# A change to a kernel

A Trainium2 kernel in Tile. Each change is traced through the code before it is run; then its result is given, and at the end why.

## The inputs

From the reference program:

~~~python
D_MODEL = 2048
BATCH = 1
SEQ = 512
DEPTH = 1
D_MIX = D_MODEL
D_LRU = D_MIX // 2
D_RWKV = D_MIX - D_LRU
LRU_HEADS = 4
LRU_HEAD_DIM = D_LRU // LRU_HEADS
CONV_WIDTH = 4
LRU_C = 8.0
RWKV_HEAD_DIM = 64
RWKV_HEADS = D_RWKV // RWKV_HEAD_DIM
W_LORA = 64
A_LORA = 64
G_LORA = 160
RWKV_PROJ_W = 3 * D_RWKV + W_LORA + A_LORA + G_LORA
IN_W = 2 * D_LRU + RWKV_PROJ_W
D_FF = -(-8 * D_MODEL // (3 * 256)) * 256
N_MOD = 6
RMS_EPS = 1e-6
GN_EPS = 64e-5
L2_EPS = 1e-12
kernel_name = "hybrid_rglru_rwkv7_adaln_layer"
_IN_SPLITS = [D_LRU, 2 * D_LRU]
_RWKV_SPLITS = [int(s) for s in np.cumsum([D_RWKV, D_RWKV, D_RWKV, W_LORA, A_LORA])]
_first_inputs = setup_inputs
~~~

The reference program's inputs, by name, type and shape:

~~~text
x: float32 [1, 512, 2048]
c: float32 [1, 2048]
w_ada: float32 [1, 2048, 12288]
b_ada: float32 [1, 12288]
norm_mix_g: float32 [1, 2048]
w_in: float32 [1, 2048, 5408]
conv_w: float32 [1, 4, 1024]
conv_b: float32 [1, 1024]
lru_wa: float32 [1, 4, 256, 256]
lru_ba: float32 [1, 1024]
lru_wx: float32 [1, 4, 256, 256]
lru_bx: float32 [1, 1024]
lru_lambda: float32 [1, 1024]
rwkv_mu: float32 [1, 3360]
rwkv_w0: float32 [1, 1024]
rwkv_w2: float32 [1, 64, 1024]
rwkv_a0: float32 [1, 1024]
rwkv_a2: float32 [1, 64, 1024]
rwkv_g2: float32 [1, 160, 1024]
rwkv_k_k: float32 [1, 1024]
rwkv_k_a: float32 [1, 1024]
rwkv_r_k: float32 [1, 16, 64]
rwkv_ln_g: float32 [1, 1024]
rwkv_ln_b: float32 [1, 1024]
w_out: float32 [1, 2048, 2048]
norm_ffn_g: float32 [1, 2048]
w_gu: float32 [1, 2048, 11264]
w_down: float32 [1, 5632, 2048]
final_norm_g: float32 [2048]
~~~

## The kernel

This version passes the check below. Parts that the changes do not touch are left out, as marked.

~~~python
from contextlib import ExitStack
import numpy as np
import concourse.bass as bass
import concourse.tile as tile
from concourse import mybir
F32 = mybir.dt.float32
BF16 = mybir.dt.bfloat16
F32R = mybir.dt.float32r
AF = mybir.ActivationFunctionType
ALU = mybir.AluOpType
AX = mybir.AxisListType
PSUM = bass.MemoryType.PSUM
DRAM = bass.MemoryType.DRAM
P = 128
S = 512
D = 2048
KT = D // P
D_LRU = 1024
D_FF = 5632
FT = D_FF // P
NPAIR = 8
NCH = 8
C = 64
# ... lines 24 to 55 left out
def _constants():
# ... lines 57 to 66 left out
    con[:, _COFF["xinit"]:][:, :P] = (
        np.arange(32)[None, :, None] == 8 * np.arange(4)[None, None, :] + r).reshape(P, P)
# ... lines 69 to 72 left out
class Layer:
    def __init__(self, ctx, tc, ins, out):
        self.ctx, self.tc, self.nc, self.i, self.out = ctx, tc, tc.nc, ins, out
    def vec(self, name, j=0):
        o = _VOFF[name] + j
        return self.vecs[:, o:o + 1]
# ... lines 79 to 81 left out
    def ps(self, tag):
        return self.psum.tile([P, S], F32, tag=tag, name=f"ps_{tag}", bufs=self.psb[tag])
    def split_into(self, hi, lo, src):
        nc = self.nc
        nc.scalar.copy(out=hi, in_=src)
        nc.vector.tensor_tensor(out=lo, in0=src, in1=hi.bitcast(F32), op=ALU.subtract)
    def open_weights(self, ctx, name, cols, raw, split):
        self.wp = ctx.enter_context(self.tc.tile_pool(name=name, bufs=2))
        self.wc, self.wb = cols, (raw, split)
    def load_split(self, src, n):
        raw = self.wp.tile([P, self.wc], F32, tag="raw", name="wraw", bufs=self.wb[0])
        self.nc.sync.dma_start(out=raw[:, :n], in_=src)
        hi = self.wp.tile([P, self.wc], F32R, tag="whi", name="whi", bufs=self.wb[1])
        lo = self.wp.tile([P, self.wc], F32R, tag="wlo", name="wlo", bufs=self.wb[1])
        with self.tc.high_priority():
            self.split_into(hi[:, :n], lo[:, :n], raw[:, :n])
        return hi, lo
    def mm3(self, ps, w, x, start, stop):
        mm = self.nc.tensor.matmul
        mm(ps, lhsT=w[0], rhs=x[0], start=start, stop=False)
        mm(ps, lhsT=w[0], rhs=x[1], start=False, stop=False)
        self.pe = mm(ps, lhsT=w[1], rhs=x[0], start=False, stop=stop).ins
    def gemm_steps(self, ps, src, acts):
        nk = len(acts)
        kp = self.wc // P
        for k0 in range(0, nk, kp):
            kn = min(kp, nk - k0)
            hi, lo = self.load_split(src[:, k0 * P:(k0 + kn) * P], kn * P)
            for k in range(kn):
                sl = slice(k * P, (k + 1) * P)
                self.mm3(ps, (hi[:, sl], lo[:, sl]), acts[k0 + k], k0 + k == 0, k0 + k == nk - 1)
                yield
    def gemm(self, *args):
        for _ in self.gemm_steps(*args):
            pass
    def weave(self, streams, filler):
        t = 0.0
        live = [[g, 0.0, None] for g in streams]
        fcond = None
        while live:
            for st in live:
                if st[1] <= t and (st[2] is None or st[2]()):
                    try:
                        with self.tc.issue_after(self.pe):
                            dur, lat, st[2] = next(st[0])
                        t += dur
                        st[1] = t + lat
                    except StopIteration:
                        live.remove(st)
                    break
            else:
                if filler is not None and (fcond is None or fcond()):
                    try:
                        fcond = next(filler)
                        t += 0.65
                    except StopIteration:
                        filler = None
                else:
                    t = min(st[1] for st in live if st[2] is None or st[2]())
    def mod_pair(self, j):
# ... lines 142 to 149 left out
        nc.vector.tensor_tensor(out=self.mod[:, j:j + 17:16], in0=part, in1=self.vecs[:, o:o + 17:16],
                                op=ALU.add)
    def mod_steps(self, js, pool, tags):
        nc = self.nc
        n = len(js)
        part = self.small.tile([P, n, 4], F32, tag="adaparts", name="adaparts", bufs=1)
        for h in range(4):
            sl = slice(h * S, (h + 1) * S)
            cb = pool.tile([P, S], F32, tag=tags[0], name="cbq", bufs=tags[1])
            nc.sync.dma_start(out=cb, in_=self.csilu[:, sl].to_broadcast([P, S]))
            for m, j in enumerate(js):
                t = pool.tile([P, S], F32, tag=tags[2], name="adaq", bufs=tags[3])
                nc.sync.dma_start(out=t, in_=self.i["w_ada"][j, :, sl])
                nc.vector.scalar_tensor_tensor(out=t, in0=t, scalar=1.0, in1=cb, op0=ALU.mult,
                                               op1=ALU.mult, accum_out=part[:, m, h:h + 1])
                yield
        dst = self.mod[:, js[0]:js[0] + n]
        nc.vector.tensor_reduce(out=dst, in_=part, op=ALU.add, axis=AX.X)
        o = _VOFF["b_ada"] + js[0]
        nc.vector.tensor_tensor(out=dst, in0=dst, in1=self.vecs[:, o:o + n], op=ALU.add)
    def mod_cols(self, *args):
        for _ in self.mod_steps(*args):
            pass
    def mod_scale(self, col, sc, g):
        self.nc.vector.scalar_tensor_tensor(
            out=col, in0=self.mod[:, sc:sc + 1], scalar=1.0, in1=g, op0=ALU.add, op1=ALU.mult)
    def square(self, acc, x, k, pool):
        if k == 0:
            self.nc.scalar.activation(out=acc, in_=x, func=AF.Square)
        else:
            t = pool.tile([P, S], F32, tag="ft", name="sqt", bufs=2)
            self.nc.scalar.activation(out=t, in_=x, func=AF.Square)
            self.nc.vector.tensor_tensor(out=acc, in0=acc, in1=t, op=ALU.add)
    def norm(self, acc, tag):
        nc = self.nc
        ps = self.ps(tag)
        for j in range(4):
            nc.tensor.matmul(ps[:, j:j + 1], lhsT=acc[:, j * P:(j + 1) * P], rhs=self.ones[:, 0:1],
                             start=True, stop=True)
        t = self.small.tile([P, 4], F32, tag="rstd", name="rstd", bufs=1)
        nc.scalar.activation(out=t, in_=ps[:, 0:4], func=AF.Sqrt, scale=1.0 / D, bias=self.eps[:, 0:1])
        nc.vector.reciprocal(out=t, in_=t)
        ps = self.ps(tag)
        for j in range(4):
            sl = slice(j * P, (j + 1) * P)
            nc.vector.tensor_scalar(out=acc[:, sl], in0=self.con("ident"), scalar1=t[:, j:j + 1],
# ... lines 196 to 220 stand in the diff
        self.y = [None] * 16
        self.ydram = [self.dram.tile([P, S], F32, name=f"y{j}") for j in range(16)]
        self.cons = self.const.tile([P, NCON], F32, name="cons")
        self.vecs = self.const.tile([P, NVEC], F32, name="vecs")
        self.mod = self.const.tile([P, 96], F32, name="mod")
        self.cols = self.const.tile([P, 32], F32, name="cols")
        self.eps = self.const.tile([P, 2], F32, name="eps")
        self.ones = self.const.tile([P, P], F32, name="ones")
        nc.gpsimd.memset(self.ones, 1.0)
        nc.gpsimd.memset(self.eps[:, 0:1], RMS_EPS)
        nc.gpsimd.memset(self.eps[:, 1:2], GN_EPS)
        self.after_project = None
        self.mixing()
        self.channel()
    def open_ada(self, ctx):
        self.ada = ctx.enter_context(self.tc.tile_pool(name="ada", bufs=2))
        self.cbc = self.ada.tile([P, D], F32, name="cbc", tag="cbc", bufs=1)
    def load_c(self):
# ... lines 239 to 241 left out
        for j in range(4):
            sl = slice(j * S, (j + 1) * S)
            ps = self.ps("mm")
            nc.tensor.matmul(ps, lhsT=self.ones[0:1, :], rhs=row[:, sl], start=True, stop=True)
            nc.scalar.activation(out=self.cbc[:, sl], in_=ps, func=AF.Silu)
    def mixing(self):
        nc, tc, i = self.nc, self.tc, self.i
        rctx = self.ctx.enter_context(ExitStack())
        self.mix_setup(rctx)
        with ExitStack() as ctx:
            self.open_ada(ctx)
            with tc.tile_pool(name="xs", bufs=1) as xs:
                self.rpool = xs
                xt = [xs.tile([P, S], F32, name=f"x{k}") for k in range(KT)]
                acc = xs.tile([P, S], F32, name="sqacc")
                for k in range(KT):
                    nc.sync.dma_start(out=xt[k], in_=i["x"][:, k])
                    self.square(acc, xt[k], k, xs)
# ... lines 260 to 264 left out
                nc.vector.tensor_scalar(out=self.omm, in0=self.vecs[:, o:o + 27], scalar1=-1.0, scalar2=1.0,
                                        op0=ALU.mult, op1=ALU.add)
                rstd = acc
                nc.scalar.copy(out=rstd, in_=self.norm(acc, "mm"))
                self.h = []
                ps7 = [self.ps(t) for t in ("mm", "mm", "gr", "gr", "st", "ch", "ch")]
                more = [i["w_in2"][0]] + [i["w_in1"][m] for m in range(3)]
                part = [xs.tile([P, S], F32, name=f"part{e}") for e in range(4)]
                def quarter(e, q, tag="y"):
# ... lines 274 to 276 left out
                    hi, lo = self.load_split(more[e][:, q * S:(q + 1) * S], S)
                    for k in range(4):
                        sl = slice(k * P, (k + 1) * P)
                        self.mm3(ps, (hi[:, sl], lo[:, sl]), self.h[4 * q + k], q + k == 0, k == 3)
                    if q < 3:
                        nc.scalar.copy(out=part[e], in_=ps)
                    return ps
                for k in range(KT):
                    self.mod_pair(k)
                    if k == 5:
# ... lines 287 to 293 stand in the diff
                        for m in range(n):
                            sl = slice(m * P, (m + 1) * P)
                            self.mm3(ps7[4 * z + m], (hi[:, sl], lo[:, sl]), self.h[k], k == 0, k == KT - 1)
                    if k % 4 == 3 and k < KT - 1:
                        for e in range(4):
                            quarter(e, k // 4)
                for m in range(3):
                    self.lora_act(m, ps7[m], xs)
                kvr = [self.mix(ps7[3 + m], m, 0) for m in range(3)]
                u1 = quarter(0, 3)
                kvr1 = [self.mix(quarter(1 + m, 3, "mm"), m, 1) for m in range(3)]
# ... lines 305 to 308 left out
    def rwkv_weave(self, kvr0, kvr1, u0):
# ... lines 310 to 312 left out
        self.done = {"main": 0, "built": 0, "inv": 0, "chunks": 0, "out": 0, "gate": 0}
        done = self.done
        def kvr(pr):
            new = []
            for m in range(3):
                ps = self.ps("mm")
                yield from self.gemm_steps(ps, i["w_in1"][3 * pr - 3 + m], self.h)
                if done["built"] < 2 * (pr - 1):
                    yield lambda: done["built"] >= 2 * (pr - 1)
                new.append(self.mix(ps, m, pr))
            self.kvr.append(new)
        def filler():
            for _ in self.lru_conv(0, u0):
                pass
            yield from self.lru_gelu(0, self.rw, ("t4", "t5", 1))
            yield from self.lru_gates(0)
            self.lru_out(0)
            for pr in range(2, NPAIR):
                j = pr // 2
                if pr % 2 == 0:
                    yield from self.lru_conv(j)
                    yield from kvr(pr)
                    yield from self.lru_gates(j)
                else:
                    yield from kvr(pr)
# ... lines 338 to 344 stand in the diff
            yield from self.project(self.ya, 1, "mm")
        def mods():
            for j in range(32, 64 + 4, 16):
                for _ in self.mod_steps(range(j, min(j + 16, 64 + 4)), self.rw, ("cbq", 1, "adaq", 2)):
                    yield 0, MODLAT[j // 16 - 2], None
                done["gate"] = 1
        def mains():
            for pr in range(NPAIR):
                yield 0, 0, lambda: done["built"] >= 2 * pr and len(self.kvr) > pr and done["out"] >= pr - 1
                yield from self.rwkv_main(pr)
        def halves(hf):
            for pr in range(NPAIR):
                yield 0, 0, lambda: (done["main"] > pr and done["built"] == 2 * pr + hf
                                     and done["chunks"] >= NCH * (pr - 1) + 4 * hf + 4)
                yield from self.rwkv_half(pr, hf)
        def chains():
            for pr in range(NPAIR):
                yield 0, 0, lambda: done["inv"] > 2 * pr
                yield from self.rwkv_chain(pr)
        self.filler = filler()
        self.weave([chains(), halves(0), halves(1), mains(), mods()], self.filler)
    def load_y(self, k, pool, fp=None):
        t = self.y[k]
        if t is None:
            if fp is None:
                t = self.wp.tile([P, self.wc], F32, tag="raw", name="yraw", bufs=self.wb[0])[:, :S]
# ... lines 371 to 378 stand in the diff
        for m in range(KT):
            p = self.ps(tags[m % len(tags)])
            yield from self.gemm_steps(p, self.i["w_out"][half, m], ys)
            self.nc.vector.scalar_tensor_tensor(
                out=self.x1[m], in0=p, scalar=self.mod[:, 32 + m:33 + m], in1=self.x1[m],
                op0=ALU.mult, op1=ALU.add)
            if self.after_project is not None:
                self.after_project(m)
    def mix_setup(self, ctx):
        nc = self.nc
        self.mx = ctx.enter_context(self.tc.tile_pool(name="mix", bufs=1))
# ... lines 390 to 394 left out
    def shift_mix(self, ps, mu, j, tag, pool=None):
        nc = self.nc
        t = (pool or self.mx).tile([P, S], F32, tag=tag, name=f"mix_{tag}", bufs=2)
        muc = self.vec(mu, j)
        o = _VOFF[mu] + j - _VOFF["mu_lora"]
        nc.scalar.activation(out=t, in_=ps, func=AF.Identity, scale=self.omm[:, o:o + 1])
        nc.vector.scalar_tensor_tensor(out=t[:, 1:], in0=ps[:, :S - 1], scalar=muc, in1=t[:, 1:],
                                       op0=ALU.mult, op1=ALU.add)
        return t
    def rwkv_setup(self, ctx):
        nc, tc = self.nc, self.tc
        self.rw = ctx.enter_context(tc.tile_pool(name="rw", bufs=1))
# ... lines 407 to 412 left out
        for nm in ("b", "k", "a", "bt", "v", "xt"):
# ... lines 414 to 417 left out
    def lora_act(self, m, ps, pool):
        nc = self.nc
        t = self.shift_mix(ps, "mu_lora", m, "ft", pool)
# ... lines 421 to 423 left out
        mv = pool.tile([P, S], F32, tag="lo", name="lora_mv", bufs=1)
        if m == 0:
            wr, ar = slice(0, 64), slice(64, 128)
            nc.scalar.activation(out=t[wr], in_=t[wr], func=AF.Tanh)
            moves = [(self.lw, wr, ar, 1), (self.la, ar, wr, 1)]
        else:
            nc.scalar.activation(out=t, in_=t, func=AF.Sigmoid)
            nc.scalar.copy(out=self.ls[0:32], in_=t[0:32])
            g = slice(96, 128)
            moves = [(self.ls, g, slice(32, 64), 0), (self.ls, g, slice(64, 96), 1)]
        for d, src, dst, low in moves:
            if d is not self.ls or not low:
                nc.scalar.copy(out=d[src], in_=t[src])
            if low:
                nc.vector.tensor_tensor(out=t[src], in0=t[src], in1=d[src].bitcast(F32), op=ALU.subtract)
            nc.sync.dma_start(out=mv[dst], in_=t[src])
            nc.scalar.copy(out=d[dst], in_=mv[dst])
    def full(self, tag, bufs=1):
        return self.rw.tile([P, S], F32, tag=tag, name=f"rw_{tag}", bufs=bufs)
    def rwkv_main(self, pr):
        nc, rw, full = self.nc, self.rw, self.full
        mm = nc.tensor.matmul
        tt, stt = nc.vector.tensor_tensor, nc.vector.scalar_tensor_tensor
        k, v, r = self.kvr[pr]
        raw = full("t3")[:, :256]
        nc.sync.dma_start(out=raw, in_=self.i["lora_w"][pr][:, :256])
        whi, wlo = (rw.tile([P, 256], F32R, tag="lw" + n, name="rw_lw" + n) for n in "hl")
        self.split_into(whi, wlo, raw)
        yield 0, 3.5, None
        def lora(ps, j, x):
            rows, cols = slice(64 * j, 64 * j + 64), slice(j * P, j * P + P)
            mm(ps, lhsT=whi[:, cols], rhs=x, start=True, stop=False)
            mm(ps, lhsT=wlo[rows, cols], rhs=x[rows], start=False, stop=True)
        ps = self.ps("st")
        lora(ps, 0, self.lw)
        sg = full("t1")
        nc.scalar.activation(out=sg, in_=ps, func=AF.Sigmoid, bias=self.vec("rwkv_w0", pr))
        ps = self.ps("gr")
        lora(ps, 1, self.la)
        a = full("a")
        nc.scalar.activation(out=a, in_=ps, func=AF.Sigmoid, bias=self.vec("rwkv_a0", pr))
        yield 0.86, LM1, None
        cum = full("t2")
        nc.vector.tensor_tensor_scan(out=cum, data0=self.keep, data1=sg, initial=0.0,
                                     op0=ALU.mult, op1=ALU.add)
# ... lines 469 to 477 left out
        nc.scalar.activation(out=kk, in_=k, func=AF.Identity, scale=self.vec("rwkv_k_k", pr))
        sq = full("t1")
        nc.scalar.activation(out=sq, in_=kk, func=AF.Square)
        ps = self.ps("st")
        mm(ps, lhsT=self.con("bones"), rhs=sq, start=True, stop=True)
        ss = full("t2")
# ... lines 484 to 487 left out
        stt(out=q, in0=q, scalar=-0.5, in1=ss, op0=ALU.mult, op1=ALU.mult)
        stt(out=kk, in0=q, scalar=1.5, in1=kk, op0=ALU.add, op1=ALU.mult)
        tt(out=kk, in0=kk, in1=rn, op=ALU.mult)
        ka1 = full("t1")
        nc.vector.tensor_scalar(out=ka1, in0=a, scalar1=-1.0, scalar2=self.vec("rwkv_k_a", pr),
                                op0=ALU.add, op1=ALU.mult)
        stt(out=k, in0=ka1, scalar=1.0, in1=k, op0=ALU.add, op1=ALU.mult)
        rk = full("t2")
        stt(out=rk, in0=r, scalar=self.vec("rwkv_r_k", pr), in1=k, op0=ALU.mult, op1=ALU.mult)
        yield 0.85, LM2, None
        ps = self.ps("st")
        mm(ps, lhsT=self.con("bones"), rhs=rk, start=True, stop=True)
        bv = full("bv", 2)
        tt(out=bv, in0=v, in1=ps, op=ALU.mult)
        tt(out=a, in0=a, in1=kk, op=ALU.mult)
        self.pairs.append((k, v, r, kk, a, pb, pi, pcs, bv, []))
        self.done["main"] += 1
        yield 0.85, LM3, None
    def rwkv_half(self, pr, hf):
        nc, rw = self.nc, self.rw
        mm = nc.tensor.matmul
        tt, stt = nc.vector.tensor_tensor, nc.vector.scalar_tensor_tensor
# ... lines 510 to 515 left out
        stt(out=ar[:, :, :C], in0=pb[:, 4 * hf:4 * hf + 4, :C], scalar=-1.0, in1=half(kk, hf),
            op0=ALU.mult, op1=ALU.mult)
        tt(out=ar[:, :, C:], in0=pb[:, 4 * hf:4 * hf + 4, 1:], in1=half(r, hf), op=ALU.mult)
        for g in range(2):
            rows, cols = slice(g * C, g * C + C), slice(g * C, g * C + C)
# ... lines 521 to 525 left out
        pv = self.ps("st").rearrange("p (c x) -> p c x", x=P)
# ... lines 527 to 531 left out
        for g in range(2):
            rows, cols = slice(g * C, g * C + C), slice(g * C, g * C + C)
            nc.scalar.copy(out=bvv[rows, :, cols], in_=pv[rows, :, :C])
        ps = self.ps("gr")
# ... lines 536 to 539 left out
        tt(out=gb, in0=pv, in1=gm.unsqueeze(1).to_broadcast([P, 4, P]), op=ALU.mult)
# ... lines 541 to 543 left out
        stt(out=d, in0=gb[:, :, 32:64], scalar=self.m01[:, 1:2], in1=d, op0=ALU.mult, op1=ALU.add)
        ps = self.ps("gr")
# ... lines 546 to 548 left out
        for g in range(2):
            rows, cols = slice(g * C, g * C + C), slice(g * C, g * C + C)
# ... lines 551 to 553 left out
        tt(out=rkt, in0=pv[:, :, C:], in1=gm[:, C:].unsqueeze(1).to_broadcast([P, 4, C]), op=ALU.mult)
# ... lines 555 to 557 left out
            ps = self.ps("st")
# ... lines 559 to 569 left out
    def rwkv_chain(self, pr):
        nc, rw, full = self.nc, self.rw, self.full
        mm = nc.tensor.matmul
        tt, stt = nc.vector.tensor_tensor, nc.vector.scalar_tensor_tensor
        pcs, bv, parts = self.pairs[pr][-3:]
        lw = self.i["lora_w"][pr]
        def small(tag, bufs=2):
# ... lines 577 to 580 left out
        raw = small("w", 1)
        nc.sync.dma_start(out=raw, in_=lw[:, 256:384])
        nc.scalar.copy(out=ws, in_=raw)
        tt(out=ws[32:64], in0=raw[32:64], in1=ws[32:64].bitcast(F32), op=ALU.subtract)
        yps = self.ps("y")
        sbd = None
        for c in range(NCH):
# ... lines 588 to 591 left out
            ba, bt, bvv, xt = (self.bd[n][hf][:, cc] for n in ("a", "bt", "v", "xt"))
            ps = self.ps("ch")[:, :P]
# ... lines 594 to 599 left out
            ps = self.ps("ch")[:, :P]
# ... lines 601 to 606 left out
                ps = self.ps("ch")[:, :P]
# ... lines 608 to 628 left out
        ps = self.ps("ch")
        mm(ps, lhsT=self.con("bones"), rhs=q, start=True, stop=True)
# ... lines 631 to 634 left out
        stt(out=q, in0=ps, scalar=self.eps[:, 1:2], in1=q, op0=ALU.add, op1=ALU.mult)
        nc.vector.tensor_scalar(out=q, in0=q, scalar1=-0.5, scalar2=1.5, op0=ALU.mult, op1=ALU.add)
        stt(out=y, in0=yps, scalar=self.vec("rwkv_ln_g", pr), in1=rn, op0=ALU.mult, op1=ALU.mult)
        tt(out=y, in0=y, in1=q, op=ALU.mult)
        stt(out=y, in0=y, scalar=self.vec("rwkv_ln_b", pr), in1=bv, op0=ALU.add, op1=ALU.add)
        ps = self.ps("ch")
        mm(ps, lhsT=wg, rhs=self.lg, start=True, stop=False)
        mm(ps, lhsT=ws, rhs=self.ls, start=False, stop=True)
        tt(out=y, in0=y, in1=ps, op=ALU.mult)
# ... lines 644 to 646 left out
    def inverse(self, hf, dg, gb):
        nc, rw = self.nc, self.rw
        mm = nc.tensor.matmul
        tt = nc.vector.tensor_tensor
        at = rw.tile([P, 32, 32], F32, tag=f"at{hf}", name="rw_at")
# ... lines 652 to 656 left out
        for s in range(31):
# ... lines 658 to 660 left out
            tt(out=x[:, s + 1:, :j], in0=x[:, s + 1:, :j], in1=pr[:, :n, :j], op=ALU.add)
        xn = rw.tile([P, 32, 4], F32, tag=f"at{hf}", name="rw_xn")
# ... lines 663 to 666 left out
        xt = self.bd["xt"][hf]
        for g in range(4):
            rows = slice(g * 32, g * 32 + 32)
            nc.gpsimd.tensor_scalar(out=xt[rows, :, rows], in0=xs[rows], scalar1=1.0,
                                    scalar2=None, op0=ALU.mult)
        yield 0, INVLAT, None
        ps = self.ps("gr").rearrange("p (c x) -> p c x", x=P)
        for c in range(4):
            for g in range(2):
                q0, q1 = slice(g * C, g * C + 32), slice(g * C + 32, g * C + C)
                mm(ps[q1, c, :32], lhsT=gb[q0, c, 32:C], rhs=xn[q0, :, c], start=True, stop=True)
        rt = rw.tile([P, 4, 32], F32, tag=f"x{hf}", name="rw_rt")
        for g in range(2):
            q1 = slice(g * C + 32, g * C + C)
            nc.scalar.copy(out=rt[q1], in_=ps[q1, :, :32])
        yield 0.43, HOP, None
        ps = self.ps("gr").rearrange("p (c x) -> p c x", x=P)
        for c in range(4):
            for g in range(2):
                q0, q1 = slice(g * C, g * C + 32), slice(g * C + 32, g * C + C)
                mm(ps[q0, c, :32], lhsT=rt[q1, c, :], rhs=xs[q1, c, :], start=True, stop=True)
        for g in range(2):
            q0, q1 = slice(g * C, g * C + 32), slice(g * C + 32, g * C + C)
            nc.scalar.copy(out=xt[q0, :, q1], in_=ps[q0, :, :32])
        yield 0.43, 1.4, None
        self.done["inv"] += 1
    def lru_setup(self, ctx):
        nc = self.nc
        self.lp = ctx.enter_context(self.tc.tile_pool(name="lru", bufs=2))
# ... lines 696 to 699 left out
        ts, tt = nc.vector.tensor_scalar, nc.vector.tensor_tensor
        ts(out=n, in0=lam, scalar1=-1.0, scalar2=None, op0=ALU.mult)
        tt(out=e, in0=lam, in1=n, op=ALU.min)
        nc.scalar.activation(out=e, in_=e, func=AF.Exp)
        ts(out=d, in0=e, scalar1=2.0, scalar2=None, op0=ALU.add)
        nc.vector.reciprocal(out=d, in_=d)
        tt(out=z, in0=e, in1=d, op=ALU.mult)
        tt(out=q, in0=z, in1=z, op=ALU.mult)
        nterm = 9
        ts(out=s, in0=q, scalar1=2.0 / (2 * nterm - 1), scalar2=2.0 / (2 * nterm - 3),
           op0=ALU.mult, op1=ALU.add)
        for j in range(nterm - 3, -1, -1):
            tt(out=s, in0=s, in1=q, op=ALU.mult)
            ts(out=s, in0=s, scalar1=2.0 / (2 * j + 1), scalar2=None, op0=ALU.add)
        tt(out=s, in0=s, in1=z, op=ALU.mult)
        ts(out=n, in0=n, scalar1=0.0, scalar2=None, op0=ALU.max)
        tt(out=s, in0=s, in1=n, op=ALU.add)
# ... lines 717 to 719 left out
    def lru_conv(self, j, pss=None):
        nc, lp = self.nc, self.lp
        stt = nc.vector.scalar_tensor_tensor
        act = nc.scalar.activation
        us, uh = self.lru_u = [], []
        for m in range(2):
# ... lines 726 to 728 left out
            else:
                ps = self.ps("mm")
                yield from self.gemm_steps(ps, self.i["w_in2"][4 * j + m - 1], self.h)
            u = lp.tile([P, S], F32, tag="u", name="lru_u", bufs=2)
            act(out=u, in_=ps, func=AF.Identity, scale=self.vec("conv_w", 4 * ct + 3),
                bias=self.vec("conv_b", ct))
            for d in (1, 2, 3):
                stt(out=u[:, d:], in0=ps[:, :S - d], scalar=self.vec("conv_w", 4 * ct + 3 - d),
                    in1=u[:, d:], op0=ALU.mult, op1=ALU.add)
            hi = lp.tile([P, S], F32R, tag="uhi", name="lru_uhi", bufs=2)
            lo = lp.tile([P, S], F32R, tag="ulo", name="lru_ulo", bufs=2)
            self.split_into(hi, lo, u)
            us.append(u)
            uh.append((hi, lo))
    def lru_gates(self, j):
        nc, lp = self.nc, self.lp
        tt, stt = nc.vector.tensor_tensor, nc.vector.scalar_tensor_tensor
# ... lines 746 to 749 left out
        for m in range(2):
            ct = 2 * j + m
            for g in range(2):
                ps = self.ps("mm")
                for k in range(2):
                    sl = slice(k * 256 + m * P, k * 256 + (m + 1) * P)
                    self.mm3(ps, (wg[g][0][:, sl], wg[g][1][:, sl]), uh[k], k == 0, k == 1)
                    yield
                t = lp.tile([P, S], F32, tag=f"g{g}", name=f"lru_g{g}", bufs=2 - g)
                act(out=t, in_=ps, func=AF.Sigmoid, bias=self.vec(("lru_ba", "lru_bx")[g], ct))
                g2[g].append(t)
        self.lru_y = g2[0]
        for m in range(2):
# ... lines 763 to 768 left out
            stt(out=th, in0=r, scalar=1.0, in1=th, op0=ALU.add, op1=ALU.mult)
            act(out=th, in_=th, func=AF.Sqrt)
            nc.gpsimd.memset(th[:, 0:1], 1.0)
            tt(out=ig, in0=ig, in1=us[m], op=ALU.mult)
            tt(out=ig, in0=ig, in1=th, op=ALU.mult)
            nc.vector.tensor_tensor_scan(out=r, data0=a, data1=ig, initial=0.0, op0=ALU.mult, op1=ALU.add)
    def lru_gelu(self, j, pool, tags):
        self.lru_g = []
        for m in range(2):
            ps = self.ps("mm")
            yield from self.gemm_steps(ps, self.i["w_in2"][4 * j + m + 1], self.h)
            t = pool.tile([P, S], F32, tag=tags[m], name="lru_ge", bufs=tags[2])
            self.nc.scalar.activation(out=t, in_=ps, func=AF.Gelu_apprx_tanh)
            self.lru_g.append(t)
    def lru_out(self, j):
        nc = self.nc
        for m in range(2):
            r = self.lru_y[m]
            nc.vector.tensor_tensor(out=r, in0=r, in1=self.lru_g[m], op=ALU.mult)
            if j < 3:
                nc.sync.dma_start(out=self.ydram[2 * j + m], in_=r)
            else:
# ... lines 791 to 857 stand in the diff
def _pack(inp):
    a = {n: np.asarray(v) for n, v in inp.items()}
    col = lambda v: np.ascontiguousarray(np.asarray(v).reshape(-1, P).T)
    o = {}
    o["x"] = np.ascontiguousarray(a["x"][0].T.reshape(KT, P, S).transpose(1, 0, 2))
    o["c"] = np.ascontiguousarray(a["c"])
    o["w_ada"] = np.ascontiguousarray(a["w_ada"][0].T).reshape(96, P, D)
    w = a["w_in"][0]
    lru, gate, rwkv = w[:, :1024], w[:, 1024:2048], w[:, 2048:]
    rr, kk, vv = rwkv[:, :1024], rwkv[:, 1024:2048], rwkv[:, 2048:3072]
    lo = rwkv[:, 3072:]
    tile_of = lambda m, j: m[:, j * P:(j + 1) * P]
    first = [lo[:, 0:128], lo[:, 128:256], lo[:, 160:288]] + [tile_of(m, 0) for m in (kk, vv, rr)] + [
        tile_of(lru, 0)]
    o["w_in0"] = np.ascontiguousarray(np.concatenate(first, axis=1).reshape(KT, P, 896))
    o["w_in1"] = _tiles(np.concatenate([tile_of(m, j) for j in range(1, 8) for m in (kk, vv, rr)], axis=1))
    o["w_in2"] = _tiles(np.concatenate(
        [tile_of(m, 2 * j + z) for j in range(4) for m in (lru, gate) for z in range(2)][1:], axis=1))
    lw = np.stack([a["lru_wa"][0], a["lru_wx"][0]], axis=1)
    o["lru_w"] = np.ascontiguousarray(lw.reshape(4, 2, 2, P, 256).transpose(0, 1, 3, 2, 4)).reshape(4, 2, P, 512)
    z = np.zeros((4, P, 1024), np.float32)
    for h in range(2):
        z[0, 64 * h:64 * h + 64] = a["rwkv_w2"][0]
        z[1, 64 * h:64 * h + 64] = a["rwkv_a2"][0]
    for h in range(1, 4):
        z[2, 32 * h:32 * h + 32] = a["rwkv_g2"][0][128:]
    z[3] = a["rwkv_g2"][0][:128]
    o["lora_w"] = np.ascontiguousarray(z.reshape(4, P, 8, P).transpose(2, 1, 0, 3)).reshape(8, P, 512)
    wo = a["w_out"][0]
    o["w_out"] = np.stack([_tiles(wo[1024:]), _tiles(wo[:1024])])
# ... lines 888 to 895 stand in the diff
    v["conv_w"] = np.ascontiguousarray(a["conv_w"][0].T.reshape(8, P, 4).transpose(0, 2, 1))
    ml = mu[3072:]
    v["mu_lora"] = np.concatenate([ml[0:128], ml[128:256], ml[160:288]])
    v["mu_r"], v["mu_k"], v["mu_v"] = mu[:1024], mu[1024:2048], mu[2048:3072]
    o["vecs"] = np.ascontiguousarray(np.concatenate([col(v[n]) for n, _ in _VEC], axis=1))
    o["cons"] = _constants()
    return o
def kernel(**inputs):
    import concourse.bacc as bacc
    from concourse.bass_utils import run_bass_kernel_spmd
    arrays = _pack(inputs)
    nc = bacc.Bacc("TRN2", target_bir_lowering=False, num_devices=1)
    ins = {n: nc.dram_tensor(f"in_{n}", a.shape, F32, kind="ExternalInput").ap() for n, a in arrays.items()}
    out = nc.dram_tensor("out_y", (P, KT, S), F32, kind="ExternalOutput").ap()
    with tile.TileContext(nc) as tc, ExitStack() as ctx:
        Layer(ctx, tc, ins, out).run()
    r = run_bass_kernel_spmd(nc, [{f"in_{n}": a for n, a in arrays.items()}], core_ids=[0])
    y = np.asarray(r.results[0]["out_y"]).reshape(P, KT, S)
    return np.ascontiguousarray(y.transpose(1, 0, 2).reshape(D, S).T).reshape(1, S, D)
~~~

## The check

Each version is built for the chip and then run in the instruction-level simulator with its race detector on. The run must end, and the outputs must be finite and agree with the reference within bounds. A version can fail by a data race, a semaphore race, a deadlock, NaN or inf, wrong values, a read of memory that it has not written, or a refusal by the build. The simulator fills memory that was never written with NaN and refuses most reads of bytes that still belong to an earlier tile. Tile gives a tile its slot at its first write; tiles of one tag take their slots in the order in which the code first writes them, while other ready work may be reordered; a deadlock over slots is found when the kernel is built.

## Change 1, to the kernel above

~~~diff
--- before.py
+++ after.py
@@ -196,25 +196,28 @@
                                     scalar2=None, op0=ALU.mult)
             nc.tensor.matmul(ps[:, sl], lhsT=self.ones, rhs=acc[:, sl], start=True, stop=True)
         return ps
-    def modulate(self, x, col, rstd, sh, lo=None):
+    def quad_view(self, k, name, dtype):
+        if k % 4 == 0:
+            self.quad[name] = self.big.tile([P, 4, S], dtype, tag="h", name=name)
+        return self.quad[name][:, k % 4]
+    def modulate(self, k, x, col, rstd, sh):
         nc = self.nc
         t = self.rpool.tile([P, S], F32, tag="ft", name="modt", bufs=2)
         nc.vector.scalar_tensor_tensor(out=t, in0=x, scalar=col, in1=rstd, op0=ALU.mult, op1=ALU.mult)
-        hi = self.big.tile([P, S], F32R, tag="h", name="hhi")
-        if lo is None:
-            lo = self.big.tile([P, S], F32R, tag="h", name="hlo")
+        hi, lo = self.quad_view(k, "hhi", F32R), self.quad_view(k, "hlo", F32R)
         nc.scalar.activation(out=hi, in_=t, func=AF.Identity, bias=sh)
-        self.last = nc.vector.scalar_tensor_tensor(out=lo, in0=t, scalar=sh, in1=hi.bitcast(F32),
-                                                   op0=ALU.add, op1=ALU.subtract).ins
+        nc.vector.scalar_tensor_tensor(out=lo, in0=t, scalar=sh, in1=hi.bitcast(F32),
+                                       op0=ALU.add, op1=ALU.subtract)
         return hi, lo
     def run(self):
         nc, tc, ctx = self.nc, self.tc, self.ctx
         i = self.i
         self.const = ctx.enter_context(tc.tile_pool(name="const", bufs=1))
         self.small = ctx.enter_context(tc.tile_pool(name="small", bufs=2))
-        self.big = ctx.enter_context(tc.tile_pool(name="big", bufs=32))
-        self.open_weights(ctx, "wm", 512, 3, 3)
-        self.wm = self.wp
+        self.big = ctx.enter_context(tc.tile_pool(name="big", bufs=8))
+        self.quad = {}
+        self.wmctx = ExitStack()
+        self.open_weights(self.wmctx, "wm", 512, 3, 3)
         self.psum = ctx.enter_context(tc.tile_pool(name="psum", bufs=1, space=PSUM))
         self.dram = ctx.enter_context(tc.tile_pool(name="ydram", bufs=1, space=DRAM))
         self.psb = {"mm": 2, "st": 1, "gr": 2, "ch": 2, "y": 1}
@@ -287,7 +290,7 @@
                         self.csilu = self.dram.tile([1, D], F32, name="csilu")
                         nc.sync.dma_start(out=self.csilu, in_=self.cbc[0:1, :])
                     self.mod_scale(self.cols[:, k:k + 1], 16 + k, self.vec("norm_mix_g", k))
-                    self.h.append(self.modulate(xt[k], self.cols[:, k:k + 1], rstd, self.mod[:, k:k + 1]))
+                    self.h.append(self.modulate(k, xt[k], self.cols[:, k:k + 1], rstd, self.mod[:, k:k + 1]))
                     for z in range(2):
                         n = 4 - z
                         hi, lo = self.load_split(i["w_in0"][k][:, z * S:z * S + n * P], n * P)
@@ -338,7 +341,11 @@
                     yield from self.lru_gelu(j, self.lp, ("u", "u", 2))
                     self.lru_out(j)
             self.ya = [self.load_y(k, self.big) for k in range(8)]
-            self.x1 = [self.big.tile([P, S], F32, tag="h", name="x1") for k in range(KT)]
+            self.x1, self.x1q = [], []
+            for k in range(KT):
+                self.x1.append(self.quad_view(k, "x1", F32))
+                if k % 4 == 0:
+                    self.x1q.append(self.quad["x1"])
             for k in range(KT):
                 nc.sync.dma_start(out=self.x1[k], in_=i["x"][:, k])
             yield lambda: done["gate"]
@@ -371,8 +378,11 @@
             else:
                 t = fp.tile([P, S], F32, tag="ft", name="yraw", bufs=2)
             self.nc.sync.dma_start(out=t, in_=self.ydram[k])
-        hi = pool.tile([P, S], F32R, tag="h", name="yhi")
-        lo = pool.tile([P, S], F32R, tag="h", name="ylo")
+        if pool is self.big:
+            hi, lo = self.quad_view(k, "yhi", F32R), self.quad_view(k, "ylo", F32R)
+        else:
+            hi = pool.tile([P, S], F32R, tag="h", name="yhi")
+            lo = pool.tile([P, S], F32R, tag="h", name="ylo")
         self.split_into(hi, lo, t)
         return hi, lo
     def project(self, ys, half, *tags):
@@ -791,67 +801,267 @@
                 self.y[2 * j + m] = r
     def channel(self):
         nc, tc, i = self.nc, self.tc, self.i
-        stt, tt = nc.vector.scalar_tensor_tensor, nc.vector.tensor_tensor
-        act = nc.scalar.activation
+        stt = nc.vector.scalar_tensor_tensor
         ctx = self.ctx
-        yp = ctx.enter_context(tc.tile_pool(name="yb", bufs=16))
-        fp = ctx.enter_context(tc.tile_pool(name="fp", bufs=2))
-        self.rpool = fp
+        self.wmctx.close()
+        self.open_weights(ctx, "wf", 1024, 10, 3)
+        self.fq = fq = ctx.enter_context(tc.tile_pool(name="fq", bufs=2))
+        self.acc = acc = fq.tile([P, S], F32, name="sqacc", bufs=1)
+        self.x1d = [self.dram.tile([P, S], F32, name=f"x1d{m}") for m in range(KT)]
         tags = ("mm", "st", "gr")
-        nps = [0]
         xt = self.x1
-        def ps():
-            nps[0] += 1
-            return self.ps(tags[nps[0] % 3])
-        acc = fp.tile([P, S], F32, name="sqacc", bufs=1)
-        yb = [self.load_y(k, yp, fp) for k in range(8, 16)]
-        for _ in self.filler:
-            pass
-        self.after_project = lambda m: self.square(acc, xt[m], m, fp)
-        mods = self.mod_steps(range(64 + 4, 80), fp, ("ft", 2, "shi", FT // 4))
-        for n, _ in enumerate(self.project(yb, 0, *tags)):
-            if n % 2 == 0:
-                next(mods, 0)
-        for _ in mods:
-            pass
-        self.open_weights(ctx, "wf", 1024, 2, 3)
+        with ExitStack() as pctx:
+            yp = pctx.enter_context(tc.tile_pool(name="yb", bufs=16))
+            fp = pctx.enter_context(tc.tile_pool(name="fp", bufs=2))
+            yb = [self.load_y(k, yp, fp) for k in range(8, 16)]
+            for _ in self.filler:
+                pass
+            def done(m):
+                self.square(acc, xt[m], m, fp)
+                nc.sync.dma_start(out=self.x1d[m], in_=xt[m])
+            self.after_project = done
+            mods = self.mod_steps(range(64 + 4, 80), fp, ("ft", 2, "ad", 4))
+            for n, _ in enumerate(self.project(yb, 0, *tags)):
+                if n % 2 == 0:
+                    next(mods, 0)
+            for _ in mods:
+                pass
         for k in range(KT):
             self.mod_scale(self.cols[:, 16 + k:17 + k], 64 + k, self.vec("norm_ffn_g", k))
         rstd = self.norm(acc, "ch")
-        h = [self.modulate(xt[k], self.cols[:, 16 + k:17 + k], rstd, self.mod[:, 48 + k:49 + k],
-                           yp.tile([P, S], F32R, tag="h", name="hlo")) for k in range(KT)]
-        last = self.last
-        NC = 4
-        FC = FT // NC
-        for cf in range(NC):
-            s = []
-            for f in range(FC):
-                m = cf * FC + f
-                pg, pu = ps(), ps()
-                self.gemm(pg, i["w_gu"][2 * m], h)
-                self.gemm(pu, i["w_gu"][2 * m + 1], h)
-                t = fp.tile([P, S], F32, tag="ft", name="sil", bufs=2)
-                act(out=t, in_=pg, func=AF.Silu)
-                tt(out=t, in0=t, in1=pu, op=ALU.mult)
-                hi = fp.tile([P, S], F32R, tag="shi", name="shi", bufs=FC)
-                lo = fp.tile([P, S], F32R, tag="slo", name="slo", bufs=FC)
-                self.split_into(hi, lo, t)
-                s.append((hi, lo))
-            if cf == 0:
-                with self.tc.issue_after(last):
-                    self.mod_cols(range(80, 96), self.wm, ("raw", 3, "raw", 3))
-            for m in range(KT):
-                p = ps()
-                self.gemm(p, i["w_down"][cf, m], s)
-                stt(out=xt[m], in0=p, scalar=self.mod[:, 80 + m:81 + m], in1=xt[m],
-                    op0=ALU.mult, op1=ALU.add)
-                if cf == NC - 1:
-                    self.square(acc, xt[m], m, fp)
+        self.cp = ctx.enter_context(tc.tile_pool(name="cp", bufs=6))
+        self.ev = ctx.enter_context(tc.tile_pool(name="ev", bufs=2))
+        chunks = [(0, 8), (16, 7), (30, 7)]
+        self.sd, where = {}, {}
+        for c, (base, n) in enumerate(chunks):
+            for e in range(2):
+                for j in range(2):
+                    w = min(4, n - 4 * j)
+                    t = self.sd[c, e, j] = self.dram.tile([P, w, S], F32, name=f"s{c}{e}{j}")
+                    for z in range(w):
+                        where[base + e * n + 4 * j + z] = t[:, z]
+        quads = [self.x1q[q] for q in range(4)]
+        def modulate(q, side):
+            sl = slice(side * 256, side * 256 + 256)
+            for z in range(4):
+                k = 4 * q + z
+                v = quads[q][:, z, sl]
+                stt(out=v, in0=v, scalar=self.cols[:, 16 + k:17 + k], in1=rstd[:, sl],
+                    op0=ALU.mult, op1=ALU.mult)
+                nc.scalar.activation(out=v, in_=v, func=AF.Identity, bias=self.mod[:, 48 + k:49 + k])
+        def view(q, side):
+            return quads[q][:, :, side * 256:side * 256 + 256]
+        pool_tt = nc.gpsimd.tensor_tensor
+        s1 = []
+        def from_h(p):
+            if p == 1:
+                modulate(0, 0)
+                modulate(1, 0)
+                return [view(0, 0), view(1, 0)]
+            if p == 2:
+                modulate(2, 0)
+                modulate(3, 0)
+                return [view(2, 0), view(3, 0)]
+            if p == 6:
+                for j in range(2):
+                    modulate(j, 1)
+                    modulate(2 + j, 1)
+                    t = self.staging()
+                    pool_tt(out=t, in0=view(j, 1), in1=view(2 + j, 1), op=ALU.subtract)
+                    pool_tt(out=view(j, 1), in0=view(j, 0), in1=view(j, 1), op=ALU.subtract)
+                    pool_tt(out=view(j, 0), in0=t, in1=view(j, 0), op=ALU.subtract)
+                    s1.append(t)
+                return [view(0, 0), view(1, 0)]
+            if p == 5:
+                return s1
+            if p == 7:
+                return [view(0, 1), view(1, 1)]
+            if p == 4:
+                return [view(2, 1), view(3, 1)]
+            s4 = [self.staging(), self.staging()]
+            for j in range(2):
+                pool_tt(out=s4[j], in0=view(2 + j, 0), in1=view(j, 0), op=ALU.add)
+            return s4
+        def from_s(c):
+            n = chunks[c][1]
+            kept = []
+            def load(e, side, j):
+                t = self.staging()[:, :min(4, n - 4 * j)]
+                nc.sync.dma_start(out=t, in_=self.sd[c, e, j][:, :, side * 256:side * 256 + 256])
+                return t
+            def get(p):
+                if p == 5:
+                    return kept
+                r = []
+                for j in range(2):
+                    if p in (1, 2, 4):
+                        r.append(load(p != 1, p == 4, j))
+                    elif p == 6:
+                        t, u = load(0, 1, j), load(1, 1, j)
+                        pool_tt(out=t, in0=t, in1=u, op=ALU.subtract)
+                        u = load(0, 0, j)
+                        pool_tt(out=u, in0=t, in1=u, op=ALU.subtract)
+                        kept.append(t)
+                        r.append(u)
+                        v = load(1, 0, j)
+                        pool_tt(out=v, in0=v, in1=u, op=ALU.add)
+                        nc.sync.dma_start(out=self.s4[j][:, :v.shape[1]], in_=v)
+                    elif p == 7:
+                        t, u = load(0, 0, j), load(0, 1, j)
+                        pool_tt(out=t, in0=t, in1=u, op=ALU.subtract)
+                        r.append(t)
+                    else:
+                        t = self.staging()[:, :min(4, n - 4 * j)]
+                        nc.sync.dma_start(out=t, in_=self.s4[j][:, :t.shape[1]])
+                        r.append(t)
+                return r
+            return get
+        self.s4 = [self.dram.tile([P, 4, 256], F32, name=f"s4{j}") for j in range(2)]
+        def gu_end(m, g, u):
+            nc.scalar.activation(out=g, in_=g, func=AF.Silu)
+            nc.vector.tensor_tensor(out=g, in0=g, in1=u, op=ALU.mult)
+            nc.sync.dma_start(out=where[m], in_=g)
+        last = {}
+        def down_end(c):
+            def end(m, g, u):
+                for t, k in ((g, m), (u, m + 8)):
+                    x = fq.tile([P, S], F32, tag="x1", name="x1t", bufs=2)
+                    nc.sync.dma_start(out=x, in_=self.x1d[k])
+                    stt(out=x, in0=t, scalar=self.mod[:, 80 + k:81 + k], in1=x, op0=ALU.mult, op1=ALU.add)
+                    if c == len(chunks) - 1:
+                        self.square(acc, x, k, fq)
+                        last[k] = x
+                    if c < len(chunks) - 1 or m < 7:
+                        nc.sync.dma_start(out=self.x1d[k], in_=x)
+            return end
+        def gu_src(m):
+            a, b = i["w_gu"][2 * m], i["w_gu"][2 * m + 1]
+            return a[:, :1024], b[:, :1024], a[:, 1024:], b[:, 1024:]
+        def down_src(c):
+            base, n = chunks[c]
+            lo, mid, hi = base * P, (base + n) * P, (base + 2 * n) * P
+            def src(m):
+                a, b = i["w_down"][m], i["w_down"][m + 8]
+                return a[:, lo:mid], b[:, lo:mid], a[:, mid:hi], b[:, mid:hi]
+            return src
+        stages = [dict(n=8, count=FT, src=gu_src, get=from_h, end=gu_end, ops={})]
+        for c in range(len(chunks)):
+            stages.append(dict(n=chunks[c][1], count=8, src=down_src(c), get=from_s(c), end=down_end(c), ops={}))
+        mods = self.mod_steps(range(80, 96), fq, ("ft", 2, "x1", 2))
+        self.ngroup = 0
+        order = (1, 2, 6, 5, 7, 4, 3)
+        g0, g1 = self.group(stages[0], 0), self.group(stages[0], 1)
+        for p in order[:-1]:
+            self.operands(stages[0], p)
+            next(g0)
+            next(g1)
+        self.operands(stages[0], 3)
+        for g in (g0, g1):
+            for _ in g:
+                pass
+        for z, st in enumerate(stages):
+            nxt = stages[z + 1] if z + 1 < len(stages) else None
+            for m in range(2 if z == 0 else 0, st["count"]):
+                g = self.group(st, m)
+                final = m == st["count"] - 1
+                for p in order:
+                    if p == 3 and final and nxt is None:
+                        self.reload(last)
+                    next(g, 0)
+                    if final and nxt is not None:
+                        self.operands(nxt, p)
+                    if z == 0 and m >= 4 and p in (6, 4):
+                        next(mods, 0)
         rstd = self.norm(acc, "ch")
+        for k in (7, 15, *[k for k in range(KT) if k not in (7, 15)]):
+            stt(out=last[k], in0=last[k], scalar=self.vec("final_norm_g", k), in1=rstd,
+                op0=ALU.mult, op1=ALU.mult)
+            nc.sync.dma_start(out=self.out[:, k], in_=last[k])
+    def reload(self, last):
         for k in range(KT):
-            stt(out=xt[k], in0=xt[k], scalar=self.vec("final_norm_g", k), in1=rstd,
-                op0=ALU.mult, op1=ALU.mult)
-            nc.sync.dma_start(out=self.out[:, k], in_=xt[k])
+            v = self.quad_view(k, "xend", F32)
+            if k not in (7, 15):
+                self.nc.sync.dma_start(out=v, in_=self.x1d[k])
+                last[k] = v
+    def staging(self):
+        t = self.wp.tile([P, self.wc], F32, tag="raw", name="stage", bufs=self.wb[0])
+        return t.rearrange("p (k n) -> p k n", n=256)
+    def operands(self, stage, p):
+        at = {1: 0, 2: 2, 6: 4, 5: 6, 7: 8, 4: 10, 3: 12}[p]
+        out = []
+        for j, src in enumerate(stage["get"](p)):
+            if 4 <= at + j < 10:
+                t = self.cp.tile([P, 4, S], F32R, tag="c", name="comb")
+            else:
+                t = self.big.tile([P, 4, S], F32R, tag="h", name="comb")
+            n = src.shape[1]
+            t = t.rearrange("p k n -> p (k n)").rearrange("p (h k n) -> p h k n", h=2, n=256)
+            self.split_into(t[:, 0, :n], t[:, 1, :n], src)
+            out.append(t)
+        stage["ops"][p] = out
+    def group(self, stage, m):
+        nc, tc = self.nc, self.tc
+        tt, pool_tt = nc.vector.tensor_tensor, nc.gpsimd.tensor_tensor
+        n = stage["n"]
+        N = n * P
+        par = self.ngroup % 2
+        self.ngroup += 1
+        raw = []
+        for src in stage["src"](m):
+            t = self.wp.tile([P, self.wc], F32, tag="raw", name="wraw", bufs=self.wb[0])[:, :N]
+            raw.append(t)
+        for z in (0, 2, 1, 3):
+            nc.sync.dma_start(out=raw[z], in_=stage["src"](m)[z])
+        b11, b12, b21, b22 = raw
+        def product(tag, p, w):
+            with tc.high_priority():
+                hi = self.wp.tile([P, self.wc], F32R, tag="whi", name="whi", bufs=self.wb[1])
+                lo = self.wp.tile([P, self.wc], F32R, tag="wlo", name="wlo", bufs=self.wb[1])
+                self.split_into(hi[:, :N], lo[:, :N], w)
+            ops = stage["ops"][p]
+            ps = self.ps(tag)[:, :256]
+            for k in range(n):
+                sl = slice(k * P, k * P + P)
+                o = ops[k // 4]
+                self.mm3(ps, (hi[:, sl], lo[:, sl]), (o[:, 0, k % 4], o[:, 1, k % 4]), k == 0, k == n - 1)
+            return ps
+        def tmp(tag):
+            return self.ev.tile([P, 256], F32, tag=tag, name="ev_" + tag, bufs=1)
+        g = self.ev.tile([P, S], F32, tag="g", name="ev_g")
+        u = self.ev.tile([P, S], F32, tag="u", name="ev_u")
+        ps = product("mm", 1, b11)
+        a = tmp("a")
+        nc.scalar.copy(out=a, in_=ps)
+        yield
+        ps = product("gr", 2, b21)
+        tt(out=g[:, :256], in0=ps, in1=a, op=ALU.add)
+        yield
+        with tc.high_priority():
+            pool_tt(out=b11, in0=b11, in1=b12, op=ALU.add)
+            t2 = self.wp.tile([P, self.wc], F32, tag="t2", name="t2", bufs=1)[:, :N]
+            tt(out=t2, in0=b11, in1=b22, op=ALU.add)
+        ps = product("ch", 6, t2)
+        with tc.high_priority():
+            tt(out=b21, in0=t2, in1=b21, op=ALU.add)
+        b = tmp("b")
+        tt(out=b, in0=ps, in1=a, op=ALU.add)
+        yield
+        p5 = product(("st", "y")[par], 5, b11)
+        tt(out=u[:, :256], in0=p5, in1=b, op=ALU.subtract)
+        yield
+        with tc.high_priority():
+            pool_tt(out=b12, in0=b12, in1=b22, op=ALU.add)
+        ps = product("mm", 7, b12)
+        c = tmp("c")
+        tt(out=c, in0=ps, in1=b, op=ALU.add)
+        tt(out=u[:, 256:], in0=p5, in1=c, op=ALU.subtract)
+        yield
+        ps = product("gr", 4, b21)
+        tt(out=g[:, 256:], in0=ps, in1=c, op=ALU.add)
+        yield
+        ps = product("ch", 3, b22)
+        tt(out=u[:, :256], in0=ps, in1=u[:, :256], op=ALU.add)
+        stage["end"](m, g, u)
 def _tiles(w, mt=None):
     k, m = w.shape
     return np.ascontiguousarray(w.reshape(k // P, P, m // P, P).transpose(2, 1, 0, 3)).reshape(m // P, P, k)
@@ -888,8 +1098,7 @@
     g = a["w_gu"][0]
     gu = _tiles(g).reshape(2, FT, P, D)
     o["w_gu"] = np.ascontiguousarray(gu.transpose(1, 0, 2, 3)).reshape(2 * FT, P, D)
-    wd = a["w_down"][0]
-    o["w_down"] = np.stack([_tiles(wd[c * 1408:(c + 1) * 1408]) for c in range(4)])
+    o["w_down"] = _tiles(a["w_down"][0])
     mu = a["rwkv_mu"][0]
     v = {n: a[n][0] for n, _ in _VEC if n in a and n != "final_norm_g"}
     v["final_norm_g"] = a["final_norm_g"]
~~~

### Trace

1. Hunks in order.
 - `modulate` now writes `quad_view` slices, and `self.last` goes.
 - `run`: pool `big` goes from 32 to 8 bufs, now of [P,4,S]. `wm` gets its own stack.
 - `mixing` passes `k`.
 - The filler keeps x1 as quads in `self.x1q`.
 - `load_y` uses quads when the pool is `big`.
 - `channel` becomes a seven-product block scheme, with pools `wf`, `fq`, `cp`, `ev`, and DRAM tiles `x1d`, `sd`, `s4`.
 - `_pack` makes `w_down` one set of tiles [16,P,5632].

2. Slots of tag "h" before the channel. A quad is 4·512·4 = 8192 bytes, and 8 make 64 KiB, as 32·2048 did. `hhi` and `hlo` for k=0,4,8,12 take 8 quads. The first write is at k%4==0 and the other three views follow. Later `yhi`/`ylo` at k=0,4 take 4 and `x1` takes 4, which is 8 again. All gemms on `self.h` stand earlier in the filler, so the old quads drain first. In the channel the first new "h" tiles are the p1 and p2 operands, four of them. They fit the ya quads, which are free after `project(self.ya, 1, "mm")`.

3. Is the algebra right? Let A11, A12 be side 0 with K halves 1 and 2, and A21, A22 side 1. Raw gives b11 = gate K1, b12 = up K1, b21 = gate K2, b22 = up K2. Activations: s1=A21−A22, s3=A11−A21, s2=s1−A11, s4=A12+s2. Weights: t1=b11+b12, t2=t1+b22, t4=t2+b21, t3=b12+b22.
 - Gate side 1 is P4+P7+P6+P1. Its b11 coefficient is A21−A22−A11+A11=A21. For b12 it is A22+A11−A21+A21−A22−A11=0, for b22 likewise 0, and for b21 it is A22. Right.
 - Up side 1 is P5−c: b11 gives 0, b12 gives A21, b22 gives A22. Right.
 - Up side 0 is P5−b+P3: b11 gives 0, b12 gives A11, b22 gives A12. Right.
 The in-place order holds. b11 reads b12 before `b12 += b22`, and b21 is split for product 2 before it becomes t4. In `from_h`, `view(j,1)` becomes s3 before `view(j,0)` becomes s2.

4. `from_s`: `load(p != 1, p == 4, j)` gives A11, A12, A22 for p=1,2,4. p=6 forms s1 (kept), s2 and s4 (to DRAM), and p=7 reloads A11−A21. Chunk 0 has base 0, n=8, so m 0..15; chunk 1 has 16..29; chunk 2 has 30..43, so 44 = FT. For n=7, j=1 the width is 3, matching `self.sd` and `s4[j][:, :3]`. `down_src(2)` spans 3840..4736..5632 and ends at the tile's edge. All `where[m]` of chunk 0 are written long before stage 1 loads them.

5. Can the "h" slots deadlock in stage 0? When p4's operands are wanted, the 8 slots hold x1 quads 0..3, p1 ×2 and p2 ×2. p4's first write needs a quad released, but the last readers of quads 0 and 1 are p3's `pool_tt(out=s4[j], ...)`, traced later. Those adds write staging tiles of tag "raw". The ten raw slots are g0's 4, g1's 4 and s1's 2, and s1 is free after p5's split into `cp`, which has slots. The adds run on GpSimd and depend on nothing of p4, so as ready work they can go first. Quads 0 and 1 are then free, p4's split takes them, quads 2 and 3 follow, and p3's tiles take those. No cycle.

6. Interleaved g0 and g1 share `a`, `b`, `c` with one buffer each. g1's copy to `a` waits for g0's `b`, which needs only product 6 of g0. g1's `b` waits for g0's `c`, product 7, which needs an "mm" bank; g0's own was freed by its copy. g1's `c` waits for g0's product 4, which step 5 lets through. p5 sits in "st" for g0 and "y" for g1 through `par`. Banks: `rstd` holds one "ch" slot, all `modulate` calls that read it stand before g0's product 6 finishes tracing, and g1's product 6 then gets the bank.

7. Later stages. In each final group `next(g, 0)` precedes `operands(nxt, p)`, so the old tile of p is read before the new one is wanted. The order in `cp` is p6, p6, p5, p5, p7, p7: six slots. Raw tiles in p6 of `from_s` are t, u, u, v per j, of which only t stays: 4 weights + 2 kept + at most 3 more, within 10.
 `reload` wants 4 "h" slots after products 1, 2 and 4 have ended. Slices 7 and 15 of `xend` are never written and never read, because `last[7]` and `last[15]` are set by `end` and held in "x1" (2 slots).

8. Operand legality. `pool_tt` touches only SBUF tiles. Every new VectorE op has at most one PSUM input: `p5` with SBUF `b` or `c`, `ps` with `a`. The Trainium skill says GpSimd cannot reach PSUM and that VectorE reads only one PSUM tensor; both hold. Matmul outputs are 256 columns in one bank.

9. AdaLN columns 80..95: `mods` yields 64 times and needs one more call. Calls come at m=4..43 for p=6 and 4, 80 in all, so `mod[80:96]` is written before any `down_end`. Columns 68..79 are drained in `pctx`.

10. Space after `pctx` closes: big 65536, wf 40960+24576+4096=69632, fq 2048+4096+4096=10240, cp 49152, ev 3072+8192=11264; together 205824. The Trainium skill leaves about 208 KiB, so about 7,000 remain for `const` and `small`. `mod`, `cols`, `eps`, `ones` take about 1.0 KiB and `vecs` about 1.2 KiB. `NCON` stands in left-out lines, so the total cannot be formed; about 1100 columns would fit. Project phase: 65536+69632+10240+32768+12288 is lower.

11. `self.wmctx.close()` stands before `for _ in self.filler`. Could the filler resume with `hi, lo` of the closed `wm`? `gemm_steps` yields between k's of one loaded block, so a stop in mid-block would use such a tile. Where the weave stops depends on latencies in left-out lines, and a filler that has run out, or stopped at a block's end, holds none. New loads use `self.wp`, now wf, with 512 ≤ 1024 columns. The printed lines do not show this to fail.

12. x1d: `done(m)` writes it after project half 0, and `after_project` is set after the filler is drained, so half 1 alone writes nothing. `x1` quads are modulated in place only afterwards. `_pack` and `w_down[m]` agree in shape.

13. Weighing. No certain fault was found. The riskiest new access is p4's operand into slots held by x1 quads, closed by the `s4` adds, which need only raw slots. What remains is the resumed filler over the closed `wm` and the tight space. The forecast is that the version passes.

Verdict before the run: it passes the check (chance of passing: 72 in 100).

### Result

The version passed the check. It also gave the right result on a Trainium2 chip.

## Why change 1 passed

A near version deadlocked:

~~~text
DeadlockException: Deadlock detected!
Tile ev_b_10614 (needed by I-10615, InstTensorCopy from kernel.py::1033) is waiting for a slot of tag 'b' of pool 'ev' (bufs=1); all of that tag's slots are held by ev_b_10581.
Tile comb_10820 (needed by I-10821, InstTensorCopy from kernel.py::86) is waiting for a slot of tag 'h' of pool 'big' (bufs=8); all of that tag's slots are held by comb_10334, comb_10337, comb_10438, comb_10441, comb_10752, comb_10755, x1_8168, x1_8169.
[cut]
~~~

From that version to this one (the hunks that bear on the fault; 5 others are left out):

~~~diff
--- before.py
+++ after.py
@@ -876,8 +876,11 @@
                 return s1
             if p == 7:
-                for j in range(2):
-                    pool_tt(out=view(2 + j, 0), in0=view(2 + j, 0), in1=view(j, 0), op=ALU.add)
                 return [view(0, 1), view(1, 1)]
-            return [view(2, p == 4), view(3, p == 4)]
+            if p == 4:
+                return [view(2, 1), view(3, 1)]
+            s4 = [self.staging(), self.staging()]
+            for j in range(2):
+                pool_tt(out=s4[j], in0=view(2 + j, 0), in1=view(j, 0), op=ALU.add)
+            return s4
         def from_s(c):
             n = chunks[c][1]
@@ -1047,24 +1041,25 @@
             t2 = self.wp.tile([P, self.wc], F32, tag="t2", name="t2", bufs=1)[:, :N]
             tt(out=t2, in0=b11, in1=b22, op=ALU.add)
-        product(r1, 6, t2, False)
-        b = copy(r1, "b")
+        ps = product("ch", 6, t2)
+        with tc.high_priority():
+            tt(out=b21, in0=t2, in1=b21, op=ALU.add)
+        b = tmp("b")
+        tt(out=b, in0=ps, in1=a, op=ALU.add)
         yield
-        r4 = self.ps(("st", "y")[par])[:, :256]
-        product(r4, 5, b11, True)
+        p5 = product(("st", "y")[par], 5, b11)
+        tt(out=u[:, :256], in0=p5, in1=b, op=ALU.subtract)
         yield
         with tc.high_priority():
             pool_tt(out=b12, in0=b12, in1=b22, op=ALU.add)
-        product(r1, 7, b12, False)
-        c = copy(r1, "c")
-        tt(out=u[:, 256:], in0=r4, in1=c, op=ALU.subtract)
+        ps = product("mm", 7, b12)
+        c = tmp("c")
+        tt(out=c, in0=ps, in1=b, op=ALU.add)
+        tt(out=u[:, 256:], in0=p5, in1=c, op=ALU.subtract)
         yield
-        with tc.high_priority():
-            tt(out=b21, in0=t2, in1=b21, op=ALU.add)
-        r3 = self.ps("ch")[:, :256]
-        product(r3, 4, b21, True)
-        tt(out=g[:, 256:], in0=r3, in1=c, op=ALU.add)
+        ps = product("gr", 4, b21)
+        tt(out=g[:, 256:], in0=ps, in1=c, op=ALU.add)
         yield
-        product(r4, 3, b22, False)
-        tt(out=u[:, :256], in0=r4, in1=b, op=ALU.subtract)
+        ps = product("ch", 3, b22)
+        tt(out=u[:, :256], in0=ps, in1=u[:, :256], op=ALU.add)
         stage["end"](m, g, u)
 def _tiles(w, mt=None):
~~~

The tightest place is stage 0's "h" tag. Operands of products 1, 2, 4 and 3 serve all 44 groups and fill all 8 slots, so every x1 quad must be released before the last operands are written.

The near version returned `[view(2, p == 4), view(3, p == 4)]` for product 3. The splits into its two new tiles read x1 quads 2 and 3, while the other six slots held operands of products 1, 2 and 4. The message shows this state: `comb_10820` waits, the slots being held by six comb tiles and `x1_8168, x1_8169`. That these are quads 2 and 3, the sources of product 3's two splits, is likely, not named.

Here `s4 = [self.staging(), self.staging()]` moves the sum into tag "raw". After those adds and product 4's split, nothing reads x1, and product 3 finds slots.

The other wait, `ev_b_10614` on `ev_b_10581`, is likely a consequence. In the near version the closing `tt(out=u[:, :256], in0=r4, in1=b, op=ALU.subtract)` kept g0's b alive until product 3. Now b is last read for c, after product 7, so g1's b does not depend on product 3.

The rule, a slot is reused only after its holder's last reader, comes from the message and the stated slot rules.

The trace in hindsight. The forecast was right. Step 5 decided it: the s4 adds need only raw slots, quads 0 and 1 go to product 4, quads 2 and 3 to product 3. Step 6 adds that b and c recycle without product 3.

Step 3 has a false sum: "Its b11 coefficient is A21−A22−A11+A11=A21". That expression equals A21−A22; product 4 adds A22, since t4 contains b11, and A22+A21−A22−A11+A11 is A21. Its conclusion holds.

Step 10's "about 1.2 KiB" for `vecs` rests on the unprinted NVEC, and `NCON` stayed open; step 11 rested on left-out latencies. Step 11's 512 columns are too few for a gemm that the filler begins after `self.open_weights(ctx, "wf", 1024, 10, 3)`: there `kp` is 8, and the eight entries of `self.ya` make one load of 1024 columns, which just fits. The pass settles the space and, for this schedule, the filler resumed after `self.wmctx.close()`.

To carry over. When long-lived operands replace their own sources in one fixed-size tag, check that each source's last reader can run without the slot that it frees; staging in another tag breaks the cycle here.
